# Forward pass of a multi-mixer decoder stack with recurrence, attention and feed-forward

A Trainium2 kernel in Tile, and a series of changes to it. Each change is traced through the code, then its result is given.

The kernel runs a recurrent mixer, a stick-breaking attention layer and a gated mixed layer, with feed-forward blocks, over 256 tokens of width 1024 on one core. Weights stream in as pieces of eight 128 x 128 tiles, and most products are formed on the tensor engine from rounded high and low parts that accumulate in PSUM banks. Python generators such as `att_chain` and `gu_chain` emit the vector and scalar work, and the `Fut` objects with the estimated times `pe_t`, `v_t` and `a_t` decide in which order the code writes the instructions. SBUF tiles mostly share the tag `big` with 46 slots, and PSUM tiles share the tags `g` and `acc` with four banks each. The semaphores between engines come from the dependencies recorded on those tiles.

## The inputs

The reference program's inputs, by name, type and shape:

~~~text
x: float32 [1, 256, 1024]
mix_norm: float32 [2, 1024]
ffn_norm: float32 [2, 1024]
final_norm: float32 [1024]
lru_w_in: float32 [1, 1024, 2048]
lru_b_in: float32 [1, 2048]
lru_conv_w: float32 [1, 4, 1024]
lru_conv_b: float32 [1, 1024]
lru_gate_w: float32 [1, 2, 4, 256, 256]
lru_gate_b: float32 [1, 2, 1024]
lru_lambda: float32 [1, 1024]
lru_w_out: float32 [1, 1024, 1024]
lru_b_out: float32 [1, 1024]
attn_w_qkv: float32 [1, 1024, 3072]
attn_w_o: float32 [1, 1024, 1024]
ffn_w_in: float32 [2, 1024, 5632]
ffn_w_out: float32 [2, 2816, 1024]
p_2: float32 [1, 1, 256, 256]
norm_gain_2: float32 [1, 1024]
w_in_2: float32 [1, 1024, 6144]
q_norm_gain_2: float32 [1, 64]
k_norm_gain_2: float32 [1, 64]
rel_bias_2: float32 [32, 8]
hgrn_lb_logits_2: float32 [1, 512]
hgrn_out_gain_2: float32 [1, 512]
w_up_a_2: float32 [1, 512, 1024]
w_up_b_2: float32 [1, 512, 1024]
w_out_2: float32 [1, 1024, 1024]
w_ple_2: float32 [1, 256, 1024]
w_ple_gate_2: float32 [1, 1024, 1024]
~~~

## The kernel

This version passes the check below. Parts that the changes do not touch are left out, as marked.

~~~python
import math
from contextlib import ExitStack
import numpy as np
import concourse.bass as bass
import concourse.bacc as bacc
import concourse.tile as tile
from concourse import mybir
from concourse.bass_utils import run_bass_kernel_spmd
F32 = mybir.dt.float32
F32R = mybir.dt.float32r
I32 = mybir.dt.int32
AF = mybir.ActivationFunctionType
OP = mybir.AluOpType
AX = mybir.AxisListType
D = 1024
S = 256
FF = 2816
NJ = FF // 128
EPS = 1e-6
NEG = -1e30
N_TILES = 2128
PIECE = 8
FIRST = 32
WARM = 7
W0 = 4
DMA_0, DMA_L = 3.5, 2.0
HP = [3.6, 6.2, 9.1, 9.1]
PLAN_A = [("r", 2, 0), ("r", 3, 0), ("g", 0, 1), ("g", 1, 1), ("b", 0, 0), ("b", 1, 0), ("g", 2, 1), ("g", 3, 1),
          ("b", 2, 0), ("b", 3, 0)]
OUT_A = 2
RAW_A = 7
FFN_CAP = 12
ORDER_E = ["aq", "ak", "av", "bi", "ag", "bg", "g0", "g1", "g2", "g3", "ple"]
FFN_CALM = 96
LOG_EXP = "natural_log_exp_and_others"
N_PIECES = N_TILES // PIECE
COLS = {}
def _cols():
    at = 0
    for name, n in [("mix0", 8), ("ffn0", 8), ("mix1", 8), ("ffn1", 8), ("final", 8), ("norm2", 8),
                    ("b_in", 16), ("conv_w", 32), ("conv_b", 8), ("gate_b", 16), ("lam", 8),
                    ("b_out", 8), ("qg", 1), ("kg", 1), ("og", 4), ("lb", 4), ("relb", 8)]:
        COLS[name] = (at, n)
        at += n
    return at
N_COLS = _cols()
def _col(a):
    return np.ascontiguousarray(np.asarray(a).reshape(-1, 128).T)
def pack_params(i):
    out = np.zeros((128, N_COLS), np.float32)
    def put(name, v):
        at, n = COLS[name]
        out[:v.shape[0], at:at + n] = v
    put("mix0", _col(i["mix_norm"][0]))
    put("mix1", _col(i["mix_norm"][1]))
# ... lines 56 to 58 left out
    put("norm2", _col(i["norm_gain_2"][0]))
    put("b_in", _col(i["lru_b_in"][0]))
    put("conv_w", np.concatenate([_col(i["lru_conv_w"][0][j]) for j in range(4)], axis=1))
    put("conv_b", _col(i["lru_conv_b"][0]))
    put("gate_b", np.concatenate([_col(i["lru_gate_b"][0][g]) for g in range(2)], axis=1))
    put("lam", _col(i["lru_lambda"][0]))
    put("b_out", _col(i["lru_b_out"][0]))
    put("qg", np.concatenate([i["q_norm_gain_2"][0]] * 2).reshape(128, 1))
    put("kg", np.concatenate([i["k_norm_gain_2"][0]] * 2).reshape(128, 1))
    put("og", _col(i["hgrn_out_gain_2"][0]))
    put("lb", _col(i["hgrn_lb_logits_2"][0]))
    put("relb", np.asarray(i["rel_bias_2"]))
    at, n = COLS["relb"]
    out[32, at:at + n] = NEG
    return out
CONST = {"ident": (0, 128), "pair": (128, 128), "negu": (256, 128), "mask": (384, 384)}
N_CONST = 768
LEVELS = [1, 2, 4, 8, 16, 32, 64]
def _bucket(n):
    if n < 16:
        return n
    return min(31, 16 + int(math.log(n / 16.0) / math.log(2048 / 16.0) * 16.0))
def make_consts():
    c = np.zeros((128, N_CONST), np.float32)
    p = np.arange(128)
    c[:, 0:128] = np.eye(128)
    c[:, 128:256] = p[:, None] // 64 == p[None, :] // 64
    c[:, 256:384] = -(p[:, None] >= p[None, :]).astype(np.float32)
    diag = np.where(p[:, None] >= p[None, :], NEG, 0.0)
    c[:, 384:512] = diag
    c[:, 640:768] = diag
    hot = np.zeros((128, 384), np.float32)
    for j in range(384):
        rel = 255 - j
        if rel >= 0:
            hot[_bucket(rel), j] = 1.0
        else:
            hot[32, j] = 1.0
    m = np.zeros((128, 7 * 64), np.int32)
    for n, b in enumerate(LEVELS):
        t = np.array([t for t in range(128) if t % (2 * b) >= b])
        m[:, n * 64:(n + 1) * 64] = (p[:, None] // (2 * b) == t[None, :] // (2 * b)) & (p[:, None] % (2 * b) < b)
    return c, hot, m
def get_weight(i, name):
    if name == "gate":
        g = np.asarray(i["lru_gate_w"][0])
# ... lines 105 to 111 left out
def pack_weights(i, order):
    assert len(order) == N_TILES
    out = np.empty((N_PIECES, 128, PIECE, 128), np.float32)
    for name in {o[0] for o in order}:
        w = get_weight(i, name)
        w4 = w.reshape(w.shape[0] // 128, 128, w.shape[1] // 128, 128)
        at = [n for n, o in enumerate(order) if o[0] == name]
        for n in at:
            _, k, m = order[n]
            out[n // PIECE, :, n % PIECE, :] = w4[k, :, m, :]
    return out.reshape(N_PIECES, 128, PIECE * 128)
TABLES = {"exp": (AF.Exp, AF.Tanh), "sigmoid": (AF.Sigmoid, AF.Tanh), "sqrt": (AF.Sqrt,), "silu": (AF.Silu,),
          "gelu": (AF.Gelu_apprx_tanh,), "ln": (AF.Ln,), LOG_EXP: (AF.Exp, AF.Ln)}
class Fut:
    def __init__(self, **kw):
        self.t = None
        self.__dict__.update(kw)
class Avail:
    def __init__(self, tag, n):
        self.tag, self.n = tag, n
class Bank:
    def __init__(self, t, tag):
        self.t, self.tag, self.fresh = t, tag, True
    def start(self):
        f, self.fresh = self.fresh, False
        return f
class Run:
# ... lines 139 to 141 left out
    MIN_AHEAD = 16
    CALM = 24
    def __init__(self, nc, tc, ctx, io):
        self.nc, self.tc, self.io = nc, tc, io
        self.sb = ctx.enter_context(tc.tile_pool(name="sb", bufs=1))
        self.ps = ctx.enter_context(tc.tile_pool(name="ps", bufs=1, space=bass.MemoryType.PSUM))
        self.dr = ctx.enter_context(tc.tile_pool(name="dr", bufs=1, space=bass.MemoryType.DRAM))
# ... lines 149 to 163 left out
    def _free(self, ap):
        n = 1
        for s in ap.shape[1:]:
            n *= s
        return n
    def _v(self, ns):
        self.v_t = max(self.v_t, self.pe_t) + ns / 1e3
        return self.v_t + 0.1
    def _a(self, ns):
        self.a_t = max(self.a_t, self.pe_t) + ns / 1e3
        return self.a_t + 0.1
    def tt(self, out, a, b, op):
        self.nc.vector.tensor_tensor(out, a, b, op)
        return self._v((self._free(out) + 66) / 0.96)
    def stt(self, out, a, s, b, op0, op1):
        self.nc.vector.scalar_tensor_tensor(out, a, s, b, op0=op0, op1=op1)
        return self._v((self._free(out) + 66) / 0.96)
    def ts(self, out, a, s1, s2, op0, op1=None, psum=False):
        if op1 is None:
            self.nc.vector.tensor_scalar(out, a, s1, None, op0=op0)
        else:
            self.nc.vector.tensor_scalar(out, a, s1, s2, op0=op0, op1=op1)
        return self._v((self._free(out) / (1 if psum else 2) + 66) / 0.96)
    def cp(self, out, a, psum=False):
        self.nc.vector.tensor_copy(out, a)
        return self._v((self._free(out) / (1 if psum else 2) + 66) / 0.96)
    def ms(self, out, v):
        self.nc.vector.memset(out, v)
        return self._v((self._free(out) / 2 + 30) / 0.96)
    def act(self, out, a, f, bias=0.0, scale=1.0, accum=None):
        kw = {} if accum is None else {"accum_out": accum}
        if f == AF.Copy:
            self.nc.scalar.activation(out, a, f, scale=scale, **kw)
        else:
            self.nc.scalar.activation(out, a, f, bias=bias, scale=scale, **kw)
        for name, fs in TABLES.items():
            if f in fs and f not in TABLES[self.table]:
                self.table = name
                self._a(1283)
                break
        x = 93 * (not isinstance(bias, float)) + 93 * (not isinstance(scale, float))
        return self._a(self._free(out) / 1.2 + 94 + x)
    def table_set(self, name):
        if self.table != name:
            self.nc.scalar.preload_act_table_set(name)
            self._a(1283)
        self.table = name
    def mm(self, out, l, r, start, stop, beside=False):
        self.nc.tensor.matmul(out, l, r, start=start, stop=stop, skip_group_check=True)
        n, m = self._free(out), self._free(l)
        if not beside:
            self.pe_t += max(n / 2400, m / 1200) + 0.0025 if l.dtype == F32R else 2 * max(n / 1200, m / 1200) + 0.005
    def big(self, name, shape=(128, 4, 256), dt=F32):
        self.n += 1
        return self.sb.tile(list(shape), dt, name=f"{name}_{self.n}", tag="big", bufs=self.BIG_BUFS)
    BIG_BUFS = 46
    def one(self, name, shape, dt=F32):
        return self.sb.tile(list(shape), dt, name=name, tag=name, bufs=1)
    def small(self, name, n):
        self.n += 1
        return self.sb.tile([128, n], F32, name=f"{name}_{self.n}", tag=f"small{n}", bufs=8 if n < 64 else 1)
    def bank(self, tag):
        while self.bank_live[tag] >= 4:
            self.advance("bank " + tag)
        self.bank_live[tag] += 1
        self.bank_free[tag].sort()
        t = self.bank_free[tag].pop(0)
        if not self.in_task:
            self.wait_to(t, "bank " + tag)
        self.n += 1
        return Bank(self.ps.tile([128, 512], F32, name=f"{tag}_{self.n}", tag=tag, bufs=4), tag)
    def free(self, b, t):
        self.bank_live[b.tag] -= 1
        self.bank_free[b.tag].append(t)
    in_task = False
    def spawn(self, gen, at=None):
        self.tasks.append([gen, self.pe_t if at is None else at])
    def _ready(self, w):
# ... lines 242 to 250 left out
    def _step(self, task):
        self.in_task = True
        try:
            w = next(task[0])
            task[1] = w
        except StopIteration:
            self.tasks.remove(task)
        self.in_task = False
# ... lines 259 to 271 left out
    def advance(self, why):
        assert not self.in_task, why
        r = [(self._ready(t[1]), n) for n, t in enumerate(self.tasks)]
        r = [x for x in r if x[0] is not None]
        assert r, f"stuck: {why}"
        t, n = min(r)
        self.wait_to(t, why)
        self._step(self.tasks[n])
    def wait_to(self, t, why):
        if t > self.pe_t + 1e-9:
            self.stalls.append((self.pe_t, t - self.pe_t, why))
            self.pe_t = t
    def need(self, fut, why):
        while self._ready(fut) is None:
            self.advance(why)
        self.wait_to(self._ready(fut) + 0.06, why)
    def flush(self):
        while self.tasks:
            self.advance("flush")
# ... lines 291 to 306 left out
    def load_ahead(self):
        while self.dma_next < N_PIECES and self.dma_next < self.raw_done + self.raw_cap:
            self.load(self.dma_next)
            self.dma_next += 1
    HALF = 4
    def skip(self):
        while self.prepped // PIECE in self.direct:
            self.prepped += PIECE
# ... lines 315 to 333 left out
    def drop_raw(self, p, t):
        del self.raw[p]
        self.raw_done += 1
        self.raw_done_t.append(t)
        self.load_ahead()
    def gemm32(self, bank, sl, name, k, m, x, stop):
        self.need(x.whole, f"{name} {k}")
        self.order.append((name, k, m))
# ... lines 342 to 365 left out
    def tick(self):
        self.poll()
        self.prep_ahead()
    def weight(self, name, k, m, cnt=1):
# ... lines 370 to 375 left out
        wh, wl, when = self.wt[p]
        self.wait_to(max(when[i] for i in range(o, o + cnt)), "weights")
        self.pos += cnt
        if self.pos % PIECE == 0:
            del self.wt[p]
        c = slice(o * 128, (o + cnt) * 128)
        return wh[:, c], wl[:, c]
    def gemm(self, bank, sl, name, k, m, x, stop):
        if self.pos // PIECE in self.direct:
            return self.gemm32(bank, sl, name, k, m, x, stop)
        self.need(x, f"{name} {k}")
        wh, wl = self.weight(name, k, m)
        out = bank.t[:, sl * 256:(sl + 1) * 256]
        self.mm(out, wh, x.hi, bank.start(), False)
        self.mm(out, wh, x.lo, False, False)
        self.mm(out, wl, x.hi, False, stop)
        self.tick()
    def gemm_t(self, banks, name, k, m, x, stop):
        self.need(x, f"{name} {k}")
        wh, wl = self.weight(name, k, m, 4)
        for t, b in enumerate(banks):
            s = slice(128 * t, 128 * t + 128)
            self.mm(b.t, x.hi[:, s], wh, b.start(), False)
            self.mm(b.t, x.lo[:, s], wh, False, False)
            self.mm(b.t, x.hi[:, s], wl, False, stop)
            self.tick()
    def round(self, out, a):
        if max(self.a_t, self.pe_t) > max(self.v_t, self.pe_t) + self.LEAN:
            return self.cp(out, a)
        return self.act(out, a, AF.Copy)
    LEAN = -0.15
    def split(self, src, hi, lo):
        t = self.round(hi, src)
        yield t
        t = self.tt(lo, src, hi.bitcast(F32), OP.subtract)
        return t
    def rsqrt(self, y, a, tmp):
        yi = y.bitcast(I32)
        self.ts(yi, a.bitcast(I32), 1, None, OP.logical_shift_right)
        self.ts(yi, yi, -1.0, float(0x5F3759DF), OP.mult, OP.add)
        for n in range(3):
            self.tt(tmp, y, y, OP.mult)
            self.stt(tmp, tmp, -0.5, a, OP.mult, OP.mult)
            t = self.stt(y, tmp, 1.5, y, OP.add, OP.mult) + 0.1
        self.v_t += 0.8
        return t + 0.8
    def row(self, out, col):
        self.mm(out, col, self.ident, True, True)
def build(r, stop_at=None):
    nc, io = r.nc, r.io
    sb = r.sb
    prm = r.one("prm", [128, N_COLS])
    h = r.one("h", [128, 8, 256])
    cst = r.one("cst", [128, N_CONST])
    hot = r.big("hot", [128, 384])
    msk = r.one("msk", [128, 448], I32)
    nc.scalar.preload_act_table_set("exp_and_others")
    def pc(name, n=0, cnt=1):
        at, _ = COLS[name]
        return prm[:, at + n:at + n + cnt]
    at = FIRST // PIECE
    r.direct = set(range(at))
    for step, n, whole in PLAN_A:
        size = 1 if step == "g" else 2
        if whole:
            r.direct |= set(range(at, at + size))
        at += size
    r.direct |= set(range(at, at + OUT_A))
    r.raw_cap = RAW_A
    ones128 = r.one("ones128", [128, 128])
    nc.vector.memset(ones128, 1.0)
    warm = r.bank("g")
    for n in range(WARM):
        nc.tensor.matmul(warm.t[:, 0:128], ones128, ones128, start=True, stop=True)
    r.free(warm, 0.0)
    nc.sync.dma_start(prm, io["params"])
    nc.sync.dma_start(h[:, 0:1], io["x"][:, 0:1])
# ... lines 453 to 455 left out
    def cc(name):
        at, n = CONST[name]
        return cst[:, at:at + n]
    r.ident = cc("ident")
    ones = ones128[:, 0:1]
    der = r.one("der", [128, 64])
    negb, cb, sp8n, sp8, g12, oml = (der[:, 0:8], der[:, 8:16], der[:, 16:24], der[:, 24:32], der[:, 32:40],
                                     der[:, 40:44])
    lbv = der[:, 44:48]
# ... lines 465 to 467 left out
    class Norm:
        def __init__(self, gain, extra=None, first=False):
            self.full = [r.big("xf") for _ in range(2)] if first else None
            self.gain, self.extra = gain, extra
            self.x = [Fut() for _ in range(8)]
# ... lines 473 to 480 left out
            for x in self.x:
                x.whole = Fut()
        def pair(self, p, src, dep):
            yield dep
            if self.full is not None:
                for c in (2 * p, 2 * p + 1):
                    x = self.x[c]
# ... lines 488 to 492 left out
                    x.t = r.tt(x.lo, f, x.hi.bitcast(F32), OP.subtract)
            for c in (2 * p, 2 * p + 1) if self.full is None else ():
                g = self.gain[:, c:c + 1]
                a = r.act(self.x[c].hi, src[:, c], AF.Copy, scale=g)
                yield a
                self.x[c].t = r.stt(self.x[c].lo, src[:, c], g, self.x[c].hi.bitcast(F32), OP.mult, OP.subtract)
            if self.q is None:
                self.q = r.big("ssq")
                self.qt = None
            first = self.qt is None
            self.qt = 0.0
            if self.extra is None:
                sq = self.q[:, 0:2] if first else r.big("sq")[:, 0:2]
                a = r.act(sq, src[:, 2 * p:2 * p + 2], AF.Square)
                if not first:
                    yield a
                    a = r.tt(self.q[:, 0:2], self.q[:, 0:2], sq, OP.add)
            else:
                sq = self.q if first else r.big("sq")
                r.act(sq[:, 0:2], src[:, 2 * p:2 * p + 2], AF.Square)
                for c in range(2):
                    a = r.act(sq[:, 2 + c], src[:, 2 * p + c], AF.Square,
                              scale=self.extra[:, 2 * p + c:2 * p + c + 1])
                if not first:
                    yield a
                    a = r.tt(self.q, self.q, sq, OP.add)
            self.pairs[p].t = a
        def stats(self, bank, want_row2=False):
            yield self.pairs
            yield max(f.t for f in self.pairs) + 0.06
            b = bank.t
            n = 1 if self.extra is None else 2
            col = b[:, 0:2 * n]
            for v in range(n):
                for i in range(2):
                    for c in range(2):
                        r.mm(col[:, 2 * v + i:2 * v + i + 1], self.q[:, 2 * v + c, 128 * i:128 * i + 128], ones,
                             bank.start(), c == 1)
            yield r.pe_t + 0.2
            a = r.small("na", 4)
            y = r.small("ny", 4)
            tmp = r.small("nt", 4)
            t = r.ts(a[:, 0:2 * n], col, 1.0 / D, EPS if n == 1 else None, OP.mult, OP.add if n == 1 else None,
                     psum=True)
            if n == 2:
                t = r.ts(a[:, 0:2], a[:, 0:2], EPS, None, OP.add)
            yield t
            yield r.rsqrt(y[:, 0:2], a[:, 0:2], tmp[:, 0:2])
            self.col = y[:, 0:2]
            if n == 2:
                r.tt(a[:, 2:4], a[:, 2:4], y[:, 0:2], OP.mult)
                r.tt(a[:, 2:4], a[:, 2:4], y[:, 0:2], OP.mult)
                yield r.ts(a[:, 2:4], a[:, 2:4], EPS, None, OP.add)
                yield r.rsqrt(y[:, 2:4], a[:, 2:4], tmp[:, 2:4])
                t = r.tt(y[:, 2:4], y[:, 2:4], y[:, 0:2], OP.mult)
                self.col = y[:, 2:4]
                yield t
            self.row1 = None
            S_ = r.sb.tile([128, 2, 256], F32, name=f"S_{r.n}", tag="S", bufs=2)
# ... lines 552 to 557 left out
            t = r.act(S_[:, 0:n], b[:, 0:256 * n].rearrange("p (a b) -> p a b", b=256), AF.Copy)
            r.free(bank, t)
            self.S = S_[:, n - 1]
            self.S1 = S_[:, 0]
            yield t
            self.s.t = t
    def bc2(ap):
        return ap[:, None, :].to_broadcast([128, 2, 256])
    def start_norm(norm, src, deps):
        for p in range(4):
            r.spawn(norm.pair(p, src, deps[p]))
    def v2(bank):
        return bank.t.rearrange("p (a b) -> p a b", b=256)
    def tail(banks, name, ks, xs, on_bank):
        def part(b, kk, last):
            for k in kk:
                for c in range(2):
                    r.gemm(banks[b], c, name, k, 2 * b + c, xs[k], last and k == kk[-1])
        part(0, ks[:-1], False)
        for b in range(4):
            if b < 3:
                part(b + 1, ks[:-1], False)
            part(b, ks[-1:], True)
            on_bank(b)
    def setup():
        yield 5.0
        P = nc.gpsimd
# ... lines 585 to 593 left out
        lam = pc("lam", 0, 8)
        r.act(w, lam, AF.Abs)
        r.act(e, w, AF.Exp, scale=-1.0)
        t = r.act(w, lam, AF.Relu, scale=-1.0)
        P.tensor_scalar(s, e, 2.0, None, op0=OP.add)
        yield t + 1.0
        nc.vector.reciprocal(s, s)
        r._v(100)
        P.tensor_tensor(s, s, e, OP.mult)
        P.tensor_tensor(q, s, s, OP.mult)
        P.tensor_scalar(e, q, 1.0 / 19, 1.0 / 17, op0=OP.mult, op1=OP.add)
        for n in (15, 13, 11, 9, 7, 5, 3, 1):
            P.tensor_tensor(e, e, q, OP.mult)
            P.tensor_scalar(e, e, 1.0 / n, None, op0=OP.add)
        P.tensor_tensor(e, e, s, OP.mult)
        P.tensor_scalar(e, e, 2.0, None, op0=OP.mult)
        P.tensor_tensor(w, w, e, OP.add)
        P.tensor_scalar(sp8, w, 8.0, None, op0=OP.mult)
        P.tensor_scalar(sp8n, w, -8.0, None, op0=OP.mult)
        spf.t = r.pe_t + 4.0
        yield spf.t
    def setup2():
# ... lines 616 to 619 left out
        yield r.tt(t4, lg, lg, OP.subtract)
        yield r.act(t4, t4, AF.Exp)
        nc.vector.reciprocal(z4, t4)
        r.tt(t4, t4, z4, OP.mult)
        r.tt(lbv, t4, t4, OP.subtract)
        yield r.ts(oml, lbv, -1.0, 1.0, OP.mult, OP.add)
        for nm, dst in (("negu", negu), ("mask", maskr), ("ident", identr)):
            yield r.act(dst, cc(nm), AF.Copy)
        yield r.ts(negones, ones128, -1.0, None, OP.mult)
        consts2.t = r.v_t
    def setup_bias():
        yield [62.0, Avail("g", 1)]
        b = r.bank("g")
        r.mm(b.t[0:8, 0:384], relb33, hot[0:33, :], True, True)
        yield r.pe_t + 0.2
        v8 = r.big("v8", [128, 384])
        t = r.cp(v8[0:8], b.t[0:8, 0:384], psum=True)
        r.free(b, t)
        yield t
        nc.gpsimd.dma_start(vrev, v8[0:8])
    spf, consts2 = Fut(), Fut()
    negu = r.one("negu", [128, 128], F32R)
    negones = r.one("negones", [128, 128], F32R)
    maskr = r.one("maskr", [128, 384], F32R)
    identr = r.one("identr", [128, 128], F32R)
    vrev = r.dr.tile([8, 384], F32, name="vrev")
    norm = Norm(pc("mix0", 0, 8), first=True)
    start_norm(norm, h, hp)
    r.spawn(setup())
    r.spawn(setup2())
    r.spawn(setup_bias())
    r.spawn(norm.stats(r.bank("acc")))
    rec = [r.big("rec") for _ in range(2)]
    whole_gates = all(w for a, n, w in PLAN_A if a == "g")
    rech = rec if whole_gates else [r.big("rech", dt=F32R) for _ in range(2)]
    recl = rec if whole_gates else [r.big("recl", dt=F32R) for _ in range(2)]
    recx = [Fut(hi=rech[c // 4][:, c % 4], lo=recl[c // 4][:, c % 4], whole=Fut(v=rec[c // 4][:, c % 4]))
            for c in range(8)]
    parted = [p for p in range(4) if ("g", p, 0) in PLAN_A]
    def q2(quads, p):
        return quads[p // 2][:, 2 * (p % 2):2 * (p % 2) + 2]
    def rec_chain(p, bank):
        yield r.pe_t + 0.2
        yield norm.s
        z = r.big("z", [128, 2, 260])
        t = r.tt(z[:, :, 3:259], v2(bank), bc2(norm.S), OP.mult)
        r.free(bank, t)
        r.cp(z[:, :, 0:3], negb[:, 2 * p:2 * p + 2, None].to_broadcast([128, 2, 3]))
        yield t
        y = q2(rec, p)
        for c in range(2):
            m = 2 * p + c
            t = r.act(y[:, c], z[:, c, 3:259], AF.Identity, bias=cb[:, m:m + 1], scale=pc("conv_w", 24 + m))
        yield t - 0.4
        for j in (2, 1, 0):
            for c in range(2):
                m = 2 * p + c
                t = r.stt(y[:, c], z[:, c, j:j + 256], pc("conv_w", 8 * j + m), y[:, c], OP.mult, OP.add)
            yield t
        recx[2 * p].whole.t = recx[2 * p + 1].whole.t = t
# ... lines 680 to 682 left out
    def b2():
        return r.bank("g")
# ... lines 685 to 694 left out
    def gate_chain(p, br, bi):
        yield [r.pe_t + 0.2, spf]
        R, I, T = q2(rg, p), q2(ig, p), q2(tl, p)
# ... lines 698 to 713 left out
        A = R
# ... lines 715 to 742 left out
    def gelu_chain(p, bank):
        yield r.pe_t + 0.2
        G = q2(ge, p)
# ... lines 746 to 753 left out
    def rec_pair(p):
        b = b2()
        for k in range(8):
            for c in range(2):
                r.gemm(b, c, "w_in", k, 8 + 2 * p + c, norm.x[k], k == 7)
        r.spawn(rec_chain(p, b))
    def branch_pair(p):
        b = b2()
        for k in range(8):
            for c in range(2):
                r.gemm(b, c, "w_in", k, 2 * p + c, norm.x[k], k == 7)
        r.spawn(gelu_chain(p, b))
    def gates(n):
        br, bi = r.bank("acc"), r.bank("acc")
        for g, b in ((0, br), (1, bi)):
            for k in range(2):
                for c in range(2):
                    r.gemm(b, c, "gate", (g * 4 + n) * 2 + k, c, recx[2 * n + k], k == 1)
        r.spawn(gate_chain(n, br, bi))
# ... lines 773 to 781 left out
    def resid_chain(bank, p, bias, done):
        yield r.pe_t + 0.2
        if bias is None:
            t = r.tt(h[:, 2 * p:2 * p + 2], v2(bank), h[:, 2 * p:2 * p + 2], OP.add)
        else:
            for c in range(2):
                m = 2 * p + c
                t = r.stt(h[:, m], v2(bank)[:, c], pc(bias, m), h[:, m], OP.add, OP.add)
        r.free(bank, t)
        done.t = t
        yield t
    def project(name, xs, nk, bias, next_gain, extra=None, accs=None, lead=0):
        nn = Norm(next_gain, extra)
        done = [Fut() for _ in range(4)]
        start_norm(nn, h, done)
        def on_bank(b):
            r.spawn(resid_chain(accs[b], b, bias, done[b]))
        tail(accs, name, list(range(lead, nk)), xs, on_bank)
        return nn
# ... lines 801 to 805 left out
    def ffn(layer, norm, next_gain, extra=None):
        r.spawn(norm.stats(r.bank("acc")))
        hx = [Fut() for _ in range(NJ)]
        def gu_chain(j, bank):
            yield r.pe_t + 0.2
            yield norm.s
            w = r.big("gu")
            t = r.tt(w[:, 0:2], v2(bank), bc2(norm.S), OP.mult)
            r.free(bank, t)
            yield t
            yield r.act(w[:, 2], w[:, 0], AF.Silu)
            yield r.tt(w[:, 3], w[:, 2], w[:, 1], OP.mult)
            o = r.big("hx", [128, 2, 256], F32R)
            hx[j].hi, hx[j].lo = o[:, 0], o[:, 1]
            t = yield from r.split(w[:, 3], o[:, 0], o[:, 1])
            hx[j].t = t
        nin, nout = f"ff_in{layer}", f"ff_out{layer}"
        bs = [r.bank("g"), r.bank("g")]
        for k in range(8):
            for j in range(2):
                for c in range(2):
                    r.gemm(bs[j], c, nin, k, j + c * NJ, norm.x[k], k == 7)
        for j in range(2):
            r.spawn(gu_chain(j, bs[j]))
        accs = None
        LAST = 4
        for j in range(2, NJ):
            b = r.bank("g")
            for k in range(8):
                for c in range(2):
                    r.gemm(b, c, nin, k, j + c * NJ, norm.x[k], k == 7)
            r.spawn(gu_chain(j, b))
            kk = j - 3
            if j == 3:
                r.CALM, r.wcap = FFN_CALM, FFN_CAP
            if j == NJ - 1:
                r.CALM, r.wcap = Run.CALM, Run.wcap
            if 0 <= kk < NJ - LAST:
                if accs is None:
                    accs = [r.bank("acc") for _ in range(4)]
                for m in range(8):
                    r.gemm(accs[m // 2], m % 2, nout, kk, m, hx[kk], False)
        return project(nout, hx, NJ, None, next_gain, extra, accs, NJ - LAST)
    norm = ffn(0, norm, pc("mix1", 0, 8))
    r.spawn(norm.stats(r.bank("acc")))
    vt = [[Fut(), Fut()], [Fut(), Fut()]]
    def v_chain(t, n, bank):
        yield r.pe_t + 0.2
        yield norm.s
        v = r.big("vt", [128, 512])
        vt[t][n].v = v
        f = r.act(v, bank.t, AF.Copy, scale=norm.col[:, t:t + 1])
        r.free(bank, f)
        vt[t][n].t = f
        yield f
    vb = [[r.bank("g") for n in range(2)] for t in range(2)]
# ... lines 862 to 869 left out
    def s8_chain():
        yield norm.s
        r.ts(S8[:, 0], norm.S, 0.125, None, OP.mult)
        s8f.t = r.cp(S8[:, 1], norm.S)
    r.spawn(s8_chain())
    ox = [Fut() for _ in range(8)]
    oq = [r.big("oh", dt=F32R) for _ in range(2)] + [r.big("ol", dt=F32R) for _ in range(2)]
    for c in range(8):
        ox[c].hi, ox[c].lo = oq[c // 4][:, c % 4], oq[2 + c // 4][:, c % 4]
    def att_chain(c, bank):
        yield [r.pe_t + 0.2, s8f, consts2]
        qk = r.big("qk", [128, 2, 256])
        t = r.tt(qk, v2(bank), S8, OP.mult)
        r.free(bank, t)
        yield t
        qq = r.big("qkr", dt=F32R)
        hi, lo = qq[:, 0:2], qq[:, 2:4]
        t = yield from r.split(qk, hi, lo)
        yield [t + 0.06, Avail("g", 2)]
        zb = [r.bank("g"), r.bank("g")]
        for n, (kx, qx) in enumerate(((hi, hi), (hi, lo), (lo, hi))):
            for o, w in ((0, 256), (128, 128)):
                for a in range(2):
                    p = slice(64 * a, 64 * a + 64)
                    r.mm(zb[a].t[:, 2 * o:2 * o + w], kx[p, 1, o:o + 128], qx[p, 0, o:256], n == 0 and o == 0, False)
        for a in range(2):
            z = zb[a].t
            r.mm(z[:, 0:384], identr, maskr, False, False)
        yield r.pe_t + 0.2
        e = r.big("e", [128, 2, 384])
        m = r.big("m", [128, 2, 384])
        for a in range(2):
            t = r.act(e[:, a], zb[a].t[:, 0:384], AF.Abs)
        yield t
        yield r.act(e, e, AF.Exp, scale=-1.0)
        yield r.act(e, e, AF.Ln, bias=1.0)
        for a in range(2):
            t = r.stt(m[:, a], zb[a].t[:, 0:384], 0.0, e[:, a], OP.max, OP.add)
        yield t
        sh = r.big("sh", [128, 2, 384], F32R)
        sl = r.big("sl", [128, 2, 384], F32R)
        t = yield from r.split(m, sh, sl)
        yield t + 0.06
        for a in range(2):
            z = zb[a].t
            for s in (sh, sl):
                r.mm(z[:, 0:384], negu, s[:, a], False, False)
                r.mm(z[:, 128:256], negones, s[:, a, 256:384], False, s is sl)
        yield r.pe_t + 0.2
        w = r.big("w", [128, 2, 384])
        for a in range(2):
            t = r.act(w[:, a], zb[a].t[:, 0:384], AF.Exp)
            r.free(zb[a], t)
        yield t + 0.06
        yield [vt[0][c // 4], vt[1][c // 4], Avail("g", 1)]
        ob = r.bank("g")
        for a in range(2):
            o = ob.t[64 * a:64 * a + 64]
            s = slice((c % 4) * 128 + a * 64, (c % 4) * 128 + a * 64 + 64)
            r.mm(o[:, 0:256], vt[0][c // 4].v[:, s], w[:, a, 0:256], True, False, beside=a == 1)
            r.mm(o[:, 128:256], vt[1][c // 4].v[:, s], w[:, a, 256:384], False, True, beside=a == 1)
        yield r.pe_t + 0.2
        t = r.act(ox[c].hi, ob.t[:, 0:256], AF.Copy)
        yield t
        t = r.tt(ox[c].lo, ob.t[:, 0:256], ox[c].hi.bitcast(F32), OP.subtract)
        r.free(ob, t)
        ox[c].t = t
    r.table_set(LOG_EXP)
    for c in range(8):
        b = r.bank("acc")
        for k in range(8):
            for i in range(2):
                r.gemm(b, i, "qkv", k, 8 * i + c, norm.x[k], k == 7)
        r.spawn(att_chain(c, b))
    accs = [r.bank("acc") for _ in range(4)]
    for k in range(5):
# ... lines 946 to 968 left out
    def evac(bank, dst, done=None, more=None):
        yield r.pe_t + 0.2
        yield norm.s
        t = r.tt(dst, v2(bank), bc2(norm.S), OP.mult)
        r.free(bank, t)
        if done is not None:
            done.t = t
    def proj4(base, dst, done, outer=False, tag="acc"):
# ... lines 977 to 996 left out
        def chain(t):
            yield r.pe_t + 0.2
            yield norm.s
            f = r.act(vs[t].v, bs[t].t, AF.Copy, scale=norm.col[:, t:t + 1])
            r.free(bs[t], f)
            vs[t].t = f
# ... lines 1003 to 1008 left out
    def x2_chain():
        yield [norm.s, lvl]
        for c in range(8):
            yield r.stt(h[:, c], h[:, c], pc("final", c), norm.S1, OP.mult, OP.mult)
        x2f.t = r.v_t
    x2f, qf, kf, pf = Fut(), Fut(), Fut(), Fut()
    hg = {}
    def silu_q():
        yield q_done
        qf.t = r.act(qb, qb, AF.Silu)
        yield qf.t
    r.spawn(silu_q())
    proj4(20, fb, f_done)
    def forget():
        yield f_done
        A, N, LS = r.big("ga_"), r.big("gn_"), r.big("gl_")
# ... lines 1025 to 1027 left out
        r.table_set(LOG_EXP)
        t = r.act(A, A, AF.Exp, scale=-1.0)
        r.act(N, N, AF.Exp, scale=-1.0)
        yield t
        t = r.act(A, A, AF.Ln, bias=1.0)
        for c in range(4):
            t2 = r.act(N[:, c], N[:, c], AF.Ln, bias=1.0, scale=lbv[:, c:c + 1])
        yield t
        t = r.stt(LS, fb, 0.0, A, OP.min, OP.subtract)
        t = r.stt(A, fb, 0.0, A, OP.max, OP.add)
        yield t
        t = r.act(A, A, AF.Exp, scale=-1.0)
        t2 = r.tt(LS, LS, N, OP.add)
        yield t
        for c in range(4):
# ... lines 1043 to 1045 left out
        yield t2
        pf.t = r.act(LS, LS, AF.Exp)
        hg["F"] = LS
    r.spawn(forget())
    dg, xg = r.big("dg", [128, 8, 128]), r.big("xg", [128, 4, 128])
    dgf, lvl = Fut(), [Fut() for _ in range(8)]
    def diag():
        yield [qf, kf, Avail("g", 2)]
        for i in range(2):
            b = r.bank("g")
            for g in range(4):
                c = slice(128 * (g % 2), 128 * (g % 2) + 128)
                a = 2 * i + g // 2
                r.mm(b.t[:, 128 * g:128 * g + 128], hg["K"][:, a, c], qb[:, a, c], b.start(), True)
            yield r.pe_t + 0.2
            t = r.tt(dg[:, 4 * i:4 * i + 4], b.t.rearrange("p (a b) -> p a b", b=128),
                     r.ident[:, None, :].to_broadcast([128, 4, 128]), OP.mult)
            r.free(b, t)
        dgf.t = t
    def halves(ap, b):
        return ap.rearrange("p h (n two b) -> p (h n) two b", two=2, b=b)
    def level_scores(n, b, K, Q):
        yield Avail("g", 1)
        bank = r.bank("g")
        if b == 128:
            for a in range(4):
                r.mm(bank.t[:, 128 * a:128 * a + 128], K[:, a, 0:128], Q[:, a, 128:256], bank.start(), True)
            yield r.pe_t + 0.2
            t = r.act(xg, bank.t.rearrange("p (a b) -> p a b", b=128), AF.Copy)
            r.free(bank, t)
            lvl[n].t = t
            return
        for g in range(8):
            a, i = divmod(g, 2)
            rhs = Q[:, a, 128 * i:128 * i + 128].rearrange("p (n two b) -> p n two b", two=2, b=b)[:, :, 1, :]
            r.mm(bank.t[:, 64 * g:64 * g + 64], K[:, a, 128 * i:128 * i + 128], rhs, bank.start(), True)
        read[n].t = r.pe_t + 0.1
        yield [r.pe_t + 0.2, dgf]
        nb = 64 // b
        out = dg.rearrange("p g (n two b) -> p g n two b", two=2, b=b)[:, :, :, 1, :]
        src = bank.t.rearrange("p (g n b) -> p g n b", n=nb, b=b)
        if b >= 32:
            for i in range(nb):
                rows = slice(2 * b * i, 2 * b * i + b)
                t = r.act(out[rows, :, i], src[rows, :, i], AF.Copy)
        else:
            m = msk[:, 64 * n:64 * n + 64].rearrange("p (n b) -> p n b", b=b)[:, None].to_broadcast([128, 8, nb, b])
            nc.vector.copy_predicated(out, m, src)
            t = r._v((512 + 66) / 0.96)
        r.free(bank, t)
        lvl[n].t = t
    read = [Fut() for _ in range(8)]
    def levels():
        yield [pf, qf, kf]
        K, Q, T = hg["K"], r.big("hq"), hg["F"]
        t = r.tt(Q, qb, T, OP.mult)
        for n, b in enumerate(LEVELS + [128]):
            r.spawn(level_scores(n, b, K, Q), at=t + 0.06)
            if b == 128:
                return
            nb = 512 // b
            Tv = T.rearrange("p h (n two) -> p (h n) two", two=2)
            if b < 64:
                T = r.big("ht", [128, 4, 128 // b])
                r.tt(T.rearrange("p h n -> p (h n)"), Tv[:, :, 0], Tv[:, :, 1], OP.mult)
            yield [read[n], dgf] if n == 0 else read[n]
            k, q = halves(K, b)[:, :, 0, :], halves(Q, b)[:, :, 1, :]
            r.tt(k, k, Tv[:, :, 1:2].to_broadcast([128, nb, b]), OP.mult)
            t = r.tt(q, q, Tv[:, :, 0:1].to_broadcast([128, nb, b]), OP.mult)
    exps_done = []
    r.spawn(diag())
    r.spawn(levels())
    r.spawn(bias_load())
# ... lines 1119 to 1121 left out
    def place(name, shape=(128, 4, 256)):
        ts_[name] = r.big(name, shape)
        return ts_[name]
    def head_norm(x, done, gain, out, to):
# ... lines 1126 to 1128 left out
        for p in range(2):
            yield [t + 0.06, Avail("g", 1)]
            b = r.bank("g")
            r.mm(b.t, cc("pair"), sq[:, 2 * p:2 * p + 2], True, True)
            yield r.pe_t + 0.2
            rr = r.big("hr", [128, 512])
# ... lines 1135 to 1143 left out
    def backwards(p):
        return ts_["qr"][:, 2 * p:2 * p + 2].rearrange("p a i b -> p (a i) b")[:, :, ::-1]
# ... lines 1146 to 1148 left out
    def moba(c):
# ... lines 1150 to 1159 left out
        P = r.big("mp", [128, 2, 384])
        for a in range(2):
            T = bias_t[c // 2][:, 2 * (c % 2) + a]
# ... lines 1163 to 1189 left out
        PT = r.big("mpt", [128, 2, 384])
# ... lines 1191 to 1214 left out
    def silu_gates():
        yield [ag_done, bg_done]
        sagf.t = r.act(ts_["ag"], ts_["ag"], AF.Silu)
        sbgf.t = r.act(ts_["bg"], ts_["bg"], AF.Silu)
        yield sbgf.t
# ... lines 1220 to 1261 left out
    def gate_cols(m):
        gt[m] = r.big("gate", [128, 2, 2, 256])
        for v in range(2):
            b = r.bank("acc")
            for k in range(8):
                for c in range(2):
                    r.gemm(b, c, "w_in2", k, 32 + 8 * v + 2 * m + c, norm.x[k], k == 7)
            r.spawn(evac(b, gt[m][:, :, v, :], g_done[2 * m + v]))
    gf = [Fut() for _ in range(4)]
    def sig_gates():
        yield moba_exp
        yield out_exp
        for m in range(4):
            yield [g_done[2 * m], g_done[2 * m + 1]]
            t = r.act(gt[m], gt[m], AF.Sigmoid)
            gf[m].t = t
            yield t
    r.spawn(sig_gates())
    plt = []
    def ple_chain(b, p):
        yield r.pe_t + 0.2
        t = r.act(q2(plt, p), v2(b), AF.Copy)
        r.free(b, t)
    def ple_cols():
        plt.extend(r.big("ple") for _ in range(2))
        for p in range(4):
            b = r.bank("acc")
            for k in range(2):
                for c in range(2):
                    r.gemm(b, c, "ple", k, 2 * p + c, px[k], k == 1)
            r.spawn(ple_chain(b, p))
# ... lines 1293 to 1322 left out
    def merge_chain(m, bank):
        yield [r.pe_t + 0.2, gf[m // 2]]
        w = r.big("mg")
        t = r.tt(w[:, 0:2], v2(bank), gt[m // 2][:, m % 2], OP.mult)
        r.free(bank, t)
        yield t
        yield r.tt(w[:, 2], w[:, 0], w[:, 1], OP.add)
        t = yield from r.split(w[:, 2], mx_[m].hi, mx_[m].lo)
        mx_[m].t = t
# ... lines 1332 to 1347 left out
    def h5_chain(p, bank):
        yield [r.pe_t + 0.2, x2f]
        hs = h[:, 2 * p:2 * p + 2]
        t = r.tt(hs, v2(bank), hs, OP.add)
        r.free(bank, t)
        yield t
        t = yield from r.split(hs, q2(h5h, p), q2(h5l, p))
        h5x[2 * p].t = h5x[2 * p + 1].t = t
    tail(accs, "out2", [5, 6, 7], mx_, lambda b: r.spawn(h5_chain(b, accs[b])))
    def out_chain(p, bank):
        yield r.pe_t + 0.2
        w = r.big("o_")
        t = r.act(w[:, 0:2], v2(bank), AF.Sigmoid)
        r.free(bank, t)
        yield t
        yield r.tt(w[:, 0:2], w[:, 0:2], q2(plt, p), OP.mult)
        yield r.tt(w[:, 2:4], w[:, 0:2], h[:, 2 * p:2 * p + 2], OP.add)
        nc.sync.dma_start(io["out"][:, 2 * p:2 * p + 2], w[:, 2:4])
    def out_one(m, bank):
        yield r.pe_t + 0.2
        w = r.big("o1", [128, 256])
        t = r.act(w, bank.t[:, 0:256], AF.Sigmoid)
        r.free(bank, t)
        yield t
        r.tt(w, w, plt[m // 4][:, m % 4], OP.mult)
        r.tt(w, w, h[:, m], OP.add)
        nc.sync.dma_start(io["out"][:, m], w)
# ... lines 1375 to 1391 left out
def program():
    nc = bacc.Bacc("TRN2", target_bir_lowering=False, num_devices=1)
    io = {}
    def inp(name, shape, dt=F32):
        io[name] = nc.dram_tensor(f"in_{name}", list(shape), dt, kind="ExternalInput").ap()
# ... lines 1397 to 1403 left out
    io["out"] = nc.dram_tensor("out_y", [128, 8, 256], F32, kind="ExternalOutput").ap()
# ... lines 1405 to 1421 left out
def kernel(**inputs):
    i = {k: np.asarray(v) for k, v in inputs.items()}
    nc, r = program()
    res = run_bass_kernel_spmd(nc, [in_arrays(i, r.order)], core_ids=[0])
    y = res.results[0]["out_y"]
    return np.ascontiguousarray(y.transpose(1, 0, 2).reshape(1024, 256).T).reshape(1, S, D)
~~~

## The check

Each version is built for the chip and then run in the instruction-level simulator with its race detector on. The run must end, and the outputs must be finite and agree with the reference within bounds. A version can fail by a data race (a PSUM bank conflict among them), a semaphore race, a deadlock, NaN or inf, wrong values, a read of memory that it has not written, or a refusal by the build. The simulator fills memory that was never written with NaN and refuses most reads of bytes that still belong to an earlier tile. Tile gives a tile its slot at its first write; tiles of one tag take their slots in the order in which the code first writes them, while other ready work may be reordered; a deadlock over slots is found when the kernel is built.

## Change 1, to the kernel above

~~~diff
--- before.py
+++ after.py
@@ -71,8 +71,8 @@
     at, n = COLS["relb"]
     out[32, at:at + n] = NEG
     return out
-CONST = {"ident": (0, 128), "pair": (128, 128), "negu": (256, 128), "mask": (384, 384)}
-N_CONST = 768
+CONST = {"ident": (0, 128), "pair": (128, 128), "negu": (256, 128), "mask": (384, 256)}
+N_CONST = 640
 LEVELS = [1, 2, 4, 8, 16, 32, 64]
 def _bucket(n):
     if n < 16:
@@ -86,7 +86,7 @@
     c[:, 256:384] = -(p[:, None] >= p[None, :]).astype(np.float32)
     diag = np.where(p[:, None] >= p[None, :], NEG, 0.0)
     c[:, 384:512] = diag
-    c[:, 640:768] = diag
+    c[:, 512:640] = diag
     hot = np.zeros((128, 384), np.float32)
     for j in range(384):
         rel = 255 - j
@@ -433,8 +433,8 @@
     def pc(name, n=0, cnt=1):
         at, _ = COLS[name]
         return prm[:, at + n:at + n + cnt]
-    at = FIRST // PIECE
-    r.direct = set(range(at))
+    at = 32 // PIECE
+    r.direct = set(range(FIRST // PIECE))
     for step, n, whole in PLAN_A:
         size = 1 if step == "g" else 2
         if whole:
@@ -640,7 +640,7 @@
     spf, consts2 = Fut(), Fut()
     negu = r.one("negu", [128, 128], F32R)
     negones = r.one("negones", [128, 128], F32R)
-    maskr = r.one("maskr", [128, 384], F32R)
+    maskr = r.one("maskr", [128, 256], F32R)
     identr = r.one("identr", [128, 128], F32R)
     vrev = r.dr.tile([8, 384], F32, name="vrev")
     norm = Norm(pc("mix0", 0, 8), first=True)
@@ -894,7 +894,8 @@
                     r.mm(zb[a].t[:, 2 * o:2 * o + w], kx[p, 1, o:o + 128], qx[p, 0, o:256], n == 0 and o == 0, False)
         for a in range(2):
             z = zb[a].t
-            r.mm(z[:, 0:384], identr, maskr, False, False)
+            r.mm(z[:, 0:384].rearrange("p (n b) -> p n b", b=128)[:, 0:3:2], identr,
+                 maskr.rearrange("p (n b) -> p n b", b=128), False, False)
         yield r.pe_t + 0.2
         e = r.big("e", [128, 2, 384])
         m = r.big("m", [128, 2, 384])
~~~

The change narrows the mask constant and `maskr` to 256 columns, adds the mask to blocks 0 and 2 of `z[:, 0:384]` through a strided output, and rewrites how `at` and `r.direct` start. Two things are to be checked: whether the two blocks of `maskr` meet the score blocks that need them, and whether `at` and `r.direct` still agree on where `PLAN_A` begins.

In `att_chain` the scores go to `zb[a].t[:, 2 * o:2 * o + w]`. With `o` at 0 that is columns 0:256, keys 0 to 127 against queries 0 to 255. With `o` at 128 it is columns 256:384, keys 128 to 255 against queries 128 to 255. Keys and queries share a range in blocks 0 and 2 only, and in block 1 every key precedes every query. `make_consts` puts `diag` at 384:512 and 512:640, which `"mask": (384, 256)` spans exactly, up to `N_CONST` at 640. The slice `[:, 0:3:2]` selects blocks 0 and 2, 256 output columns for the 256 of `maskr`. The score matmuls have already set the written-bits there, so with a start flag of False the mask is added to the scores.

`FIRST` is 32 and `PIECE` is 8, so `32 // PIECE` and `FIRST // PIECE` are both 4. A recurrent pair uses 8 x 2 = 16 tiles, so pairs 0 and 1 fill 32 tiles, pieces 0 to 3. `PLAN_A` opens with `("r", 2, 0)` at piece 4, directly after the set {0, 1, 2, 3}.

Verdict: it passes the check.

Result: the version passed the check.

## Change 2, on top of change 1

~~~diff
--- before.py
+++ after.py
@@ -886,49 +886,52 @@
         hi, lo = qq[:, 0:2], qq[:, 2:4]
         t = yield from r.split(qk, hi, lo)
         yield [t + 0.06, Avail("g", 2)]
-        zb = [r.bank("g"), r.bank("g")]
+        ba, bb = r.bank("g"), r.bank("g")
+        za, zb = v2(ba), bb.t[:, 0:256].rearrange("p (a b) -> p a b", b=128)
         for n, (kx, qx) in enumerate(((hi, hi), (hi, lo), (lo, hi))):
-            for o, w in ((0, 256), (128, 128)):
-                for a in range(2):
-                    p = slice(64 * a, 64 * a + 64)
-                    r.mm(zb[a].t[:, 2 * o:2 * o + w], kx[p, 1, o:o + 128], qx[p, 0, o:256], n == 0 and o == 0, False)
-        for a in range(2):
-            z = zb[a].t
-            r.mm(z[:, 0:384].rearrange("p (n b) -> p n b", b=128)[:, 0:3:2], identr,
-                 maskr.rearrange("p (n b) -> p n b", b=128), False, False)
+            for a in range(2):
+                p = slice(64 * a, 64 * a + 64)
+                r.mm(za[:, a], kx[p, 1, 0:128], qx[p, 0, :], n == a == 0, False)
+            for a in range(2):
+                p = slice(64 * a, 64 * a + 64)
+                r.mm(zb[:, a], kx[p, 1, 128:256], qx[p, 0, 128:256], n == a == 0, False)
+        m2 = maskr.rearrange("p (a b) -> p a b", b=128)
+        r.mm(za[:, :, 0:128], identr, m2, False, False)
+        r.mm(zb, identr, m2, False, False)
         yield r.pe_t + 0.2
-        e = r.big("e", [128, 2, 384])
-        m = r.big("m", [128, 2, 384])
-        for a in range(2):
-            t = r.act(e[:, a], zb[a].t[:, 0:384], AF.Abs)
+        ca, cb = slice(0, 512), slice(512, 768)
+        parts = ((ca, ba.t), (cb, bb.t[:, 0:256]))
+        e = r.big("e", [128, 768])
+        m = r.big("m", [128, 768])
+        for cs, z in parts:
+            t = r.act(e[:, cs], z, AF.Abs)
         yield t
         yield r.act(e, e, AF.Exp, scale=-1.0)
         yield r.act(e, e, AF.Ln, bias=1.0)
-        for a in range(2):
-            t = r.stt(m[:, a], zb[a].t[:, 0:384], 0.0, e[:, a], OP.max, OP.add)
-        yield t
-        sh = r.big("sh", [128, 2, 384], F32R)
-        sl = r.big("sl", [128, 2, 384], F32R)
+        for cs, z in parts:
+            t = r.stt(m[:, cs], z, 0.0, e[:, cs], OP.max, OP.add)
+        yield t
+        sh = r.big("sh", [128, 768], F32R)
+        sl = r.big("sl", [128, 768], F32R)
         t = yield from r.split(m, sh, sl)
         yield t + 0.06
-        for a in range(2):
-            z = zb[a].t
-            for s in (sh, sl):
-                r.mm(z[:, 0:384], negu, s[:, a], False, False)
-                r.mm(z[:, 128:256], negones, s[:, a, 256:384], False, s is sl)
+        for s in (sh, sl):
+            r.mm(ba.t, negu, s[:, ca], False, False)
+            r.mm(bb.t[:, 0:256], negu, s[:, cb], False, s is sl)
+            r.mm(za[:, :, 128:256], negones, s[:, cb].rearrange("p (a b) -> p a b", b=128), False, s is sl)
         yield r.pe_t + 0.2
-        w = r.big("w", [128, 2, 384])
-        for a in range(2):
-            t = r.act(w[:, a], zb[a].t[:, 0:384], AF.Exp)
-            r.free(zb[a], t)
+        w = r.big("w", [128, 768])
+        for b, (cs, z) in zip((ba, bb), parts):
+            t = r.act(w[:, cs], z, AF.Exp)
+            r.free(b, t)
         yield t + 0.06
         yield [vt[0][c // 4], vt[1][c // 4], Avail("g", 1)]
         ob = r.bank("g")
         for a in range(2):
             o = ob.t[64 * a:64 * a + 64]
             s = slice((c % 4) * 128 + a * 64, (c % 4) * 128 + a * 64 + 64)
-            r.mm(o[:, 0:256], vt[0][c // 4].v[:, s], w[:, a, 0:256], True, False, beside=a == 1)
-            r.mm(o[:, 128:256], vt[1][c // 4].v[:, s], w[:, a, 256:384], False, True, beside=a == 1)
+            r.mm(o[:, 0:256], vt[0][c // 4].v[:, s], w[:, 256 * a:256 * a + 256], True, False, beside=a == 1)
+            r.mm(o[:, 128:256], vt[1][c // 4].v[:, s], w[:, 512 + 128 * a:640 + 128 * a], False, True, beside=a == 1)
         yield r.pe_t + 0.2
         t = r.act(ox[c].hi, ob.t[:, 0:256], AF.Copy)
         yield t
~~~

The change regroups the attention scores of both heads by key block into banks `ba` and `bb`, with `e`, `m`, `sh`, `sl` and `w` flattened to 768 columns. Two things are to be checked: whether the `n == a == 0` starts leave every column of each bank with its complete sum, and whether the slices `ca`, `cb` and those of `w` select the same head and block throughout.

`n == a == 0` is true for one matmul per bank. It clears the written-bits of that bank; head 1's first product then finds clear bits in its own columns and overwrites, and later products add, so the flags alone count each term once. `ca` is 0:512 and `cb` is 512:768. `w[:, 256 * a:256 * a + 256]` is head `a` of `ba`, and `w[:, 512 + 128 * a:640 + 128 * a]` is head `a` of `bb`, so the slices agree.

A third fact is the rows that feed each product. `p` is partitions 0:64 for head 0 and 64:128 for head 1, so the two `r.mm(za[:, a], ...)` calls come from different row tiles. Both write all 128 partitions of `ba`, one 2 KiB bank, at columns 0:256 and 256:512. The version it starts from gave each head its own `zb[a]`.

The Trainium skill's "TensorE: Matmul & The Clock Gate" states that matmuls in distinct row groups run concurrently, and its "PSUM — Partial Sum Buffer" that such writes into one bank and quadrant collide. Nothing but queue order separates the calls, so at `n` = 0 heads 0 and 1 race on `ba`.

Verdict: it fails with a data race.

Result: the version failed with a data race.

~~~text
PsumBankConflict: PSUM bank conflict (core 0): PE WRITE(g_486_3791) and the earlier PE WRITE(g_486_3791) both use PSUM bank 2, partitions 0-31, and nothing orders them: the earlier instruction is PE instruction #2297 and engine PE is only synchronized with PE instructions through #2266. PSUM collision: two Tensor Engine matmuls from different row tiles (stationary operands at SBUF partitions 0 and 64, tiling mode 64x128) write the same PSUM bank quadrant (partitions 0-127 and 0-127) without ordering. The PE array runs different row tiles of one tiling mode concurrently; on trn2 this is NRT error 1004 (PSUM_COLLISION) at 4 or more fp32 columns per matmul and silently wrong sums at 1-2 columns. Order the two with a semaphore wait, or put them on different banks. (neuron-cc's scheduler fences such pairs, in a pass concourse does not run; Tile serializes the accesses to each PSUM bank.)
[cut]
~~~

## Change 3, on top of change 1

~~~diff
--- before.py
+++ after.py
@@ -21,6 +21,7 @@
 N_TILES = 2128
 PIECE = 8
 FIRST = 32
+LONE = 32
 WARM = 7
 W0 = 4
 DMA_0, DMA_L = 3.5, 2.0
@@ -30,6 +31,7 @@
 OUT_A = 2
 RAW_A = 7
 FFN_CAP = 12
+LAST = 5
 ORDER_E = ["aq", "ak", "av", "bi", "ag", "bg", "g0", "g1", "g2", "g3", "ple"]
 FFN_CALM = 96
 LOG_EXP = "natural_log_exp_and_others"
@@ -522,12 +524,12 @@
             yield max(f.t for f in self.pairs) + 0.06
             b = bank.t
             n = 1 if self.extra is None else 2
+            q = self.q[:, 0:2 * n].rearrange("p (v c) t -> p v c t", c=2)
+            yield r.tt(q[:, :, 0], q[:, :, 0], q[:, :, 1], OP.add) + 0.06
             col = b[:, 0:2 * n]
             for v in range(n):
                 for i in range(2):
-                    for c in range(2):
-                        r.mm(col[:, 2 * v + i:2 * v + i + 1], self.q[:, 2 * v + c, 128 * i:128 * i + 128], ones,
-                             bank.start(), c == 1)
+                    r.mm(col[:, 2 * v + i:2 * v + i + 1], q[:, v, 0, 128 * i:128 * i + 128], ones, bank.start(), True)
             yield r.pe_t + 0.2
             a = r.small("na", 4)
             y = r.small("ny", 4)
@@ -828,14 +830,13 @@
         for j in range(2):
             r.spawn(gu_chain(j, bs[j]))
         accs = None
-        LAST = 4
         for j in range(2, NJ):
             b = r.bank("g")
             for k in range(8):
                 for c in range(2):
                     r.gemm(b, c, nin, k, j + c * NJ, norm.x[k], k == 7)
             r.spawn(gu_chain(j, b))
-            kk = j - 3
+            kk = j - (LAST - 1)
             if j == 3:
                 r.CALM, r.wcap = FFN_CALM, FFN_CAP
             if j == NJ - 1:
~~~

The change sums the two chunks of `self.q` before one matmul per column in `stats`, makes `LAST` a module constant of 5, ties `kk` to it, and adds `LONE`. Two things are to be checked: whether the loop and `project` together issue every `nout` row block exactly once, and whether `q[:, v, 0]` holds the full sum when the matmuls read it.

`NJ` is 2816 // 128 = 22, so `j` runs from 2 to 21 and `kk = j - (LAST - 1)` from -2 to 17. The test `0 <= kk < NJ - LAST` accepts 0 to 16, at `j` = 4 to 20, and each accepted `kk` issues its eight column tiles. `project` receives the lead 22 - 5 = 17, so `tail` gets `ks` of 17 to 21. For every bank, `part` issues 17 to 20 and then 21 with stop. The 22 row blocks each appear once, and `gemm` calls `self.need(x, ...)`, so no `hx` entry is read before it exists.

In `stats`, `yield self.pairs` holds the code back until all four pairs have been written. The `r.tt` then writes `q[:, :, 0]`, a view of the tile `self.q`, and the matmuls read that same tile, so the recorded dependency makes the tensor engine wait for the add. Each column of `col` now has one matmul, carrying E + O. The first clears the bank's written-bits through `bank.start()`, and the others land on clear bits and overwrite. `LONE` is read nowhere.

Verdict: it passes the check.

Result: the version passed the check.

## Change 4, on top of change 3

~~~diff
--- before.py
+++ after.py
@@ -31,7 +31,6 @@
 OUT_A = 2
 RAW_A = 7
 FFN_CAP = 12
-LAST = 5
 ORDER_E = ["aq", "ak", "av", "bi", "ag", "bg", "g0", "g1", "g2", "g3", "ple"]
 FFN_CALM = 96
 LOG_EXP = "natural_log_exp_and_others"
@@ -830,13 +829,14 @@
         for j in range(2):
             r.spawn(gu_chain(j, bs[j]))
         accs = None
+        LAST = 4
         for j in range(2, NJ):
             b = r.bank("g")
             for k in range(8):
                 for c in range(2):
                     r.gemm(b, c, nin, k, j + c * NJ, norm.x[k], k == 7)
             r.spawn(gu_chain(j, b))
-            kk = j - (LAST - 1)
+            kk = j - 3
             if j == 3:
                 r.CALM, r.wcap = FFN_CALM, FFN_CAP
             if j == NJ - 1:
~~~

The change removes the module constant `LAST`, sets a local `LAST = 4` in `ffn`, and computes `kk` as `j - 3`. Two things are to be checked: whether every use of `LAST` lies where the local name is defined, and whether the `kk` loop and the `NJ - LAST` lead given to `project` cover each `hx` entry exactly once.

The name `LAST` is read in two places: the test `0 <= kk < NJ - LAST` inside the `j` loop, and the last argument `NJ - LAST` of the closing `project` call. Both stand in the body of `ffn`, after `LAST = 4`, which is set before the loop begins. `gu_chain` and `project` do not read the name, since `project` takes the number through its parameter `lead`. The new `kk = j - 3` needs no constant. Each call of `ffn` sets its own local, so nothing depends on the removed module line.

`NJ` is 22, so `j` = 2 to 21 gives `kk` = -1 to 18. The test accepts 0 to 17, at `j` = 3 to 20, and each of these issues eight tiles against `hx[kk]`. `project` then receives 22 - 4 = 18, and `list(range(lead, nk))` is 18, 19, 20, 21. In `tail`, each of the four banks gets 18 to 20 from `ks[:-1]` and 21 from `ks[-1:]`, the last with stop. All 22 `hx` entries are used once per output tile, and `need` in `gemm` holds each use until its chain has set `hx[j].t`.

Verdict: it passes the check.

Result: the version passed the check.

## Change 5, to the kernel above

~~~diff
--- before.py
+++ after.py
@@ -86,7 +86,7 @@
     c[:, 256:384] = -(p[:, None] >= p[None, :]).astype(np.float32)
     diag = np.where(p[:, None] >= p[None, :], NEG, 0.0)
     c[:, 384:512] = diag
-    c[:, 640:768] = diag
+    c[:, 512:640] = diag
     hot = np.zeros((128, 384), np.float32)
     for j in range(384):
         rel = 255 - j
~~~

The change writes the second `diag` block of the constants to columns 512:640 instead of 640:768, leaving `CONST`, `N_CONST` and the mask matmul as they are. Two things are to be checked: whether block 128:256 of `z[:, 0:384]` receives the mask values its scores require, and whether block 256:384 receives the mask values its scores require.

`z[:, 128:256]` comes from the score matmul with `o` at 0: keys 0 to 127 against queries 128 to 255. Every key precedes every query, so this block needs a mask of zero. `CONST` still gives `"mask": (384, 384)`, so `maskr` holds columns 384:768 and its middle block is columns 512:640. Those now hold `diag`, and `r.mm(z[:, 0:384], identr, maskr, False, False)` adds -1e30 to the 128 x 129 / 2 = 8256 scores of the block whose row index is not below the column index. `AF.Exp` then gives those allowed keys a weight of zero.

`z[:, 256:384]` comes from `o` at 128: keys 128 to 255 against queries 128 to 255, so it needs `diag`. Its mask is columns 640:768, which nothing writes after `np.zeros`, so zero is added. A query there keeps its own key and later keys, and their terms in `m` also enter the sums that `negu` and `negones` subtract. The weights `w` of queries 128 to 255 are wrong in both blocks, and the attention output built from them carries finite but false values onward.

Verdict: it gives wrong values.

Result: the version gave wrong values.

~~~text
output 0 (1, 256, 1024): relative error 6.348e-01 (under 2e-2 is asked for); farthest at (0, 214, 507): -6.136951923370361 for 1.463291883468628
~~~
